# Two transformer layers with three attention units and a 32-expert MoE

A Trainium2 kernel in Tile, and a series of changes to it. Each change is traced through the code, then its result is given.

For each layer, `mixer` walks the list from `steps`: projections, attention units advanced one piece at a time as generators, and `ada` steps that compute modulation columns (`mods`) and gate rows (`gr`). The expert stage then routes tokens, runs 32 experts in a pipelined loop, and handles experts with more tokens than one chunk in a dynamic `For_i` loop. Weights stream on the sync queue through a ring of three slots, joined in the expert stage by five `ring2` slots, in the order that `plan` derives from the same step list. Matmuls accumulate in PSUM, which the vector and scalar engines evacuate. Dependencies follow the order of accesses in the code, and a tile waits for a free slot of its tag at its first write.

## The inputs

The reference program's inputs, by name, type and shape:

~~~text
x: float32 [1, 512, 1024]
c: float32 [1, 1024]
norm1_g: float32 [2, 1024]
norm2_g: float32 [2, 1024]
ada_w: float32 [2, 1024, 6144]
ada_b: float32 [2, 6144]
w_in: float32 [2, 1024, 2844]
b_forget: float32 [2, 4]
cmp_pos_k: float32 [2, 32, 64]
cmp_w1_k: float32 [2, 2048, 128]
cmp_w2_k: float32 [2, 128, 64]
cmp_pos_v: float32 [2, 32, 64]
cmp_w1_v: float32 [2, 2048, 128]
cmp_w2_v: float32 [2, 128, 64]
out_norm_g: float32 [2, 1024]
w_out: float32 [2, 1024, 1024]
router_group_w: float32 [2, 1024, 4]
router_group_b: float32 [2, 4]
router_expert_w: float32 [2, 1024, 32]
router_expert_b: float32 [2, 32]
expert_w1: float32 [2, 32, 1024, 512]
expert_w3: float32 [2, 32, 1024, 512]
expert_w2: float32 [2, 32, 512, 1024]
final_g: float32 [1024]
~~~

## The kernel

This version passes the check below. Parts that the changes do not touch are left out, as marked.

~~~python
import math
from contextlib import ExitStack
import numpy as np
import concourse.bass as bass
import concourse.tile as tile
from concourse import mybir
from concourse.bass import ds
F32 = mybir.dt.float32
F32R = mybir.dt.float32r
BF = mybir.dt.bfloat16
I32 = mybir.dt.int32
AF = mybir.ActivationFunctionType
OP = mybir.AluOpType
AX = mybir.AxisListType.X
PSUM = bass.MemoryType.PSUM
D, S, L = 1024, 512, 2
NE, DE = 32, 512
EPS = 1e-6
NEG = -1e30
NK = D // 128
NT = S // 128
THETA = 500000.0
LOG_EXP = "natural_log_exp_and_others"
C_ID, C_SEL, C_PM, C_VALID, C_COS, C_SIN, C_CCOS, C_CSIN, C_TRI, C_IOTA, C_I16 = (
    0, 128, 129, 130, 131, 643, 1155, 1219, 1283, 1411, 1476)
C_ONE = C_TRI + 127
CF_W = 1492
B_ID, B_CAU, B_STR, B_CMP, B_LT, B_BLK, B_FOX, B_E32 = 0, 128, 256, 384, 512, 640, 768, 1280
CB_W = 1344
S_N1, S_N2, S_ON, S_RB, S_BF, S_PE, S_WR, S_W2K, S_W2V, S_ADA = (
    0, 8, 16, 24, 60, 64, 96, 384, 512, 576)
SM_W = 608
MOD = {"sh1": 0, "sc1": 1, "g1": 2, "sh2": 3, "sc2": 4, "g2": 5}
def constants():
# ... lines 35 to 39 left out
    def tables(pos):
        ang = pos.astype(np.float32)[None, :] * inv[d % 8].astype(np.float32)[:, None]
        c, s = np.cos(ang), np.sin(ang)
        c[d >= 16] = 1.0
        s[d < 8] *= -1
        s[d >= 16] = 0.0
        return c, s
    cf[:, C_COS:C_COS + 512], cf[:, C_SIN:C_SIN + 512] = tables(np.arange(512))
    end = np.tile(np.arange(32) * 16 + 31, 2)
# ... lines 49 to 71 left out
    cb[e, B_E32 + 32 + (e ^ 1)] = 1.0
    return cf, cb
RING, RING2 = 3, 5
BUFS = {"L": 18, "W": 8, "P": 4, "o": 6, "us": 4}
SLOTS = {"ring": RING, "ring2": RING2}
ROT = [i ^ 8 if i < 16 else i for i in range(32)]
UNITS = ("sb", "nsa", "fox")
class K:
    def __init__(self, ctx, tc, a, taps=None, layers=(0, 1), moe=True):
        self.ctx, self.tc, self.nc, self.a = ctx, tc, tc.nc, a
        self.taps = taps or {}
        self.layers, self.moe_on = layers, moe
        self.P = ctx.enter_context(tc.tile_pool(name="persist", bufs=1))
        self.free = {"ring": RING}
        self.pools = {"ring": ctx.enter_context(tc.tile_pool(name="ring", bufs=RING))}
        self.tiles, self.todo = {}, []
        self.flip = 0
        self.plan()
        self.run()
    def steps(self, l):
        first = l == self.layers[0]
        ada = [("ada", l, nm, c) for nm in ("g1", "sh2", "sc2", "g2") for c in range(2)]
        if first and len(self.layers) > 1:
            ada += [("ada", 1, nm, c) for nm in ("sh1", "sc1") for c in range(2)]
        st = [("ada", l, nm, c) for nm in ("sc1", "sh1") for c in range(2)] if first else []
        st += [("ln",), ("v", 2), ("qk", 6), ("qk", 7)]
        rest = self.order()
        n, m, done = len(ada), sum(x[0] not in UNITS for x in rest), 0
        for x in rest:
            st.append(x)
            if x[0] not in UNITS:
                k = n * (done + 1) // m - n * done // m
                done += 1
                st += ada[:k]
                ada = ada[k:]
        return st
    def order(self):
        nsa = lambda pr: [("nsa",)] * 8
        return ([("sb",)] * 9 + [("v", 0), ("qk", 2), ("qk", 3), ("qk", 0), ("cmp",), ("qk", 1), ("wo", (6, 7))]
                + nsa(0) + [("qk", 4)] + nsa(1) + [("qk", 5)] + nsa(2) + [("v", 1)] + nsa(3) + [("nsa",)]
                + [("fox",)] * 9 + [("wo", (0, 1)), ("router",), ("wo", (2, 3, 4)), ("wo", (5,))])
    def plan(self):
        a, t = self.a, self.todo
        for l in self.layers:
            for s in self.steps(l):
                if s[0] == "ada":
                    _, m, nm, c = s
                    col = MOD[nm] * 1024 + c * 512
                    for h in range(2):
                        src = a["ada_w"][m].rearrange("(k p) n -> p k n", p=128)[:, 4 * h:4 * h + 4, col:col + 512]
                        t.append((("ada", m, nm, c, h), src, [128, 4, 512]))
                elif s[0] == "qk":
                    t.append((("wqk", l, s[1]), a["wqk"][l, s[1]], [128, NK, 256]))
                elif s[0] == "v":
                    for h in range(2 if s[1] == 0 else 1):
                        w, n = ((284, 4), (256, 8), (256, 8))[s[1]]
                        t.append((("wv", l, s[1], h), a["wv%d" % s[1]][l, :, n * h:n * h + n, :], [128, n, w]))
                elif s[0] == "cmp":
                    for kv in "kv":
                        src = a["cmp_w1_" + kv][l].rearrange("(m p) n -> p m n", p=128)
                        t.append((("cmp", l, kv), src, [128, 16, 128]))
                elif s[0] == "wo":
                    for k in s[1]:
                        t.append((("wo", l, k), a["w_out"][l, 128 * k:128 * k + 128, :], [128, D]))
            if self.moe_on:
                for e in range(NE):
                    for h in range(2):
                        for w in ("w1", "w3"):
                            src = a["expert_" + w][l, e].rearrange("(k p) n -> p k n", p=128)[:, 4 * h:4 * h + 4, :]
                            t.append(((w, l, e, h), src, [128, 4, 512]))
                    for h in range(2):
                        src = a["expert_w2"][l, e].rearrange("(k p) n -> p k n", p=128)[:, 2 * h:2 * h + 2, :]
                        t.append((("w2", l, e, h), src, [128, 2, 1024]))
        self.next = 0
    def pump(self):
        while self.next < len(self.todo):
# ... lines 148 to 154 left out
            x = self.pools[pool].tile(shape, F32, name="ring_" + "_".join(map(str, key)), tag=pool, bufs=SLOTS[pool])
            self.nc.sync.dma_start(out=x, in_=src)
            self.tiles[key] = x, pool
    def get(self, *key):
        if key not in self.tiles:
            self.pump()
        return self.tiles[key][0]
    def done(self, *key):
        self.free[self.tiles.pop(key)[1]] += 1
        self.pump()
    def tap(self, name, ap):
        if name in self.taps:
            self.nc.sync.dma_start(out=self.taps[name], in_=ap)
    def ev(self, out, in_):
        self.flip ^= 1
        if self.flip:
            self.nc.scalar.copy(out, in_)
        else:
            self.nc.vector.tensor_copy(out, in_)
    def split(self, hi, lo, x, he=None, le=None):
        (he or self.nc.scalar.copy)(hi, x)
        (le or self.nc.vector).tensor_sub(lo, x, hi)
    def t4(self, tag, shape, dt, name):
        return (self.P if tag == "L" else self.M).tile(shape, dt, name=name, tag=tag, bufs=BUFS[tag])
    def bank(self, name="bank"):
        if self.nb == 8:
            tag = "up" if name == "up" else "b"
        else:
            tag = "T" if name in ("T", "Sc", "hn", "lg", "cmp_p", "cmp_q", "cmp_r") else "pj"
        return self.ps.tile([128, 512], F32, name=name, tag=tag, bufs={"b": 6, "up": 2, "T": 2, "pj": 2}[tag])
    def banks2(self, name):
        return self.ps.tile([128, 2, 512], F32, name=name, tag="S", bufs=2)
    def run(self):
        nc, P, a = self.nc, self.P, self.a
        nc.scalar.preload_act_table_set(LOG_EXP)
        self.layer = self.layers[0]
        self.cT = P.tile([128, NK], F32, name="cT")
        nc.gpsimd.dma_start(out=self.cT, in_=a["c"])
        self.x = P.tile([128, NT, D], F32, name="x")
        self.cf = P.tile([128, CF_W], F32, name="cf")
        self.pump()
        nc.gpsimd.dma_start(out=self.x, in_=a["x"].rearrange("(t p) d -> p t d", p=128))
        nc.gpsimd.dma_start(out=self.cf[:, :C_COS], in_=a["cf"][:, :C_COS])
        self.consts()
        self.mods, self.gr, self.sm = {}, {}, {}
        for l in self.layers:
            self.layer = l
            with ExitStack() as c:
                self.M = c.enter_context(self.tc.tile_pool(name=f"mix{l}", bufs=1, reuse_waits="tile"))
                self.ps = c.enter_context(self.tc.tile_pool(name=f"mps{l}", bufs=1, space=PSUM, reuse_waits="tile"))
                self.nb = 4
                self.mixer()
            if self.moe_on:
                with ExitStack() as c:
                    self.M = c.enter_context(self.tc.tile_pool(name=f"moe{l}", bufs=1, reuse_waits="tile"))
                    self.ps = c.enter_context(self.tc.tile_pool(name=f"eps{l}", bufs=1, space=PSUM, reuse_waits="tile"))
                    self.nb = 8
                    self.pools["ring2"], self.free["ring2"] = self.M, RING2
                    self.moe()
                    del self.pools["ring2"], self.free["ring2"]
        self.final()
    def consts(self):
        nc, P, a = self.nc, self.P, self.a
        self.ones_bf = P.tile([128, 128], BF, name="ones_bf")
        nc.vector.memset(self.ones_bf, 1.0)
        self.ident = self.cf[:, C_ID:C_ID + 128]
        self.eps = P.tile([128, 1], F32, name="eps")
        nc.vector.memset(self.eps, EPS)
        e = P.tile([128, NK], F32, name="silu_e")
# ... lines 224 to 227 left out
    def late(self):
        nc, P, a = self.nc, self.P, self.a
        load = lambda out, in_: self.tc.keep_in_program_order(nc.gpsimd.dma_start(out=out, in_=in_))
        self.cbf = P.tile([128, B_BLK], BF, name="cbf")
        self.cr = P.tile([128, CB_W - B_BLK], F32R, name="cr")
        for o, out in ((0, self.cbf), (B_BLK, self.cr)):
            w = out.shape[1]
            cb = self.t4("L", [128, w], F32, "cb")
            load(cb, a["cb"][:, o:o + w])
            nc.vector.tensor_copy(out, cb)
        load(self.cf[:, C_COS:], a["cf"][:, C_COS:])
        for l in self.layers:
            self.smalls(l, load)
    def smalls(self, l, load=None):
        nc = self.nc
        load = load or nc.gpsimd.dma_start
        if l not in self.sm:
            self.sm[l] = self.P.tile([128, SM_W], F32, name=f"sm{l}")
            load(out=self.sm[l], in_=self.a["sm"][l])
            self.gr[l] = self.P.tile([128, 512], F32, name=f"gr{l}")
            for i in range(4):
                load(out=self.gr[l][32 * i:32 * i + 1, :], in_=self.a["adag"][l, i:i + 1, :])
            self.mods[l] = self.P.tile([128, 32], F32, name=f"mods{l}")
    def ada(self, l, nm, c):
        nc = self.nc
        s = self.M.tile([128, 512], F32, name="ada_s", tag="us", bufs=BUFS["us"])
        one = self.cf[:, C_SEL:C_SEL + 1]
        if l == self.layers[0] and nm in ("sh1", "sc1"):
            p = self.bank("ada_p")
            for h in range(2):
                w = self.get("ada", l, nm, c, h)
                for j in range(4):
                    nc.tensor.matmul(p[32 * j:32 * j + 32, :], self.cT[:, 4 * h + j:4 * h + j + 1].to_broadcast([128, 32]),
                                     w[:, j, :], start=h == 0, stop=h == 1, skip_group_check=True,
                                     tile_position=(0, 32 * j))
                self.done("ada", l, nm, c, h)
            nc.scalar.copy(s, p)
        else:
            one = self.cf[:, C_ONE:C_ONE + 1]
            for h in range(2):
                w = self.get("ada", l, nm, c, h)
                for j in range(4):
                    k = self.cT[:, 4 * h + j:4 * h + j + 1]
                    if h == 0 and j == 0:
                        nc.vector.tensor_scalar_mul(s, w[:, j, :], k)
                    else:
                        nc.vector.scalar_tensor_tensor(s, w[:, j, :], k, s, op0=OP.mult, op1=OP.add)
                self.done("ada", l, nm, c, h)
        q = self.bank("ada_q")
        if nm in ("g1", "g2"):
            i = 32 * ({"g1": 0, "g2": 2}[nm] + c)
            nc.tensor.matmul(q, one.to_broadcast([128, 128]), s, start=True, stop=True)
            r = self.gr[l][i:i + 1, :]
            nc.vector.tensor_add(r, r, q[i:i + 1, :])
            return
        i = {"sh1": 0, "sc1": 1, "sh2": 2, "sc2": 3}[nm]
        for j in range(4):
            nc.tensor.matmul(q[:, j:j + 1], s[:, 128 * j:128 * j + 128], one,
                             start=j == 0, stop=j == 3, skip_group_check=True)
        o = 8 * i + 4 * c
        m = self.mods[l][:, o:o + 4]
        nc.vector.tensor_add(m, q[:, :4], self.sm[l][:, S_ADA + o:S_ADA + o + 4])
        if nm[:2] == "sc":
            n = (S_N1 if nm == "sc1" else S_N2) + 4 * c
            nc.vector.scalar_tensor_tensor(m, m, 1.0, self.sm[l][:, n:n + 4], op0=OP.add, op1=OP.mult)
    def gate_rows(self, l, g, out):
        for c in range(2):
            i = 32 * ({"g1": 0, "g2": 2}[g] + c)
            p = self.bank("gb_p")
            self.nc.tensor.matmul(p, self.cf[i:i + 1, C_SEL:C_SEL + 1].to_broadcast([1, 128]), self.gr[l][i:i + 1, :], start=True, stop=True,
                                  tile_position=(i, 0))
            if g == "g1":
                self.ev(out[:, 512 * c:512 * c + 512], p)
            else:
                for b in range(2):
                    self.ev(out[64 * b:64 * b + 64, b ^ c, :], p[64 * b:64 * b + 64, :])
    def rstd(self, t, junk, table=False):
        nc = self.nc
        ss = self.M.tile([128, 2], F32, name="ss", bufs=4)
        nc.scalar.activation(junk, self.x[:, t, :], AF.Square, accum_out=ss[:, 0:1])
        if table:
            self.tc.keep_in_program_order(nc.scalar.preload_act_table_set(LOG_EXP))
        nc.scalar.activation(ss[:, 1:2], ss[:, 0:1], AF.Ln, scale=1.0 / D, bias=self.eps)
        nc.scalar.activation(ss[:, 1:2], ss[:, 1:2], AF.Exp, scale=-0.5)
        return ss[:, 1:2]
    def add_to_x(self, p, t, c):
        x = self.x[:, t, 512 * c:512 * c + 512]
        self.nc.vector.tensor_add(x, x, p)
    def mixer(self):
        l = self.layer
        self.smalls(l)
        self.h, self.Q, self.Kt, self.V, self.O = None, {}, {}, {}, {}
        do = {"ada": self.ada, "wo": self.out_proj, "ln": self.ln1, "qk": self.proj_qk, "v": self.proj_v,
              "cmp": self.compress, "router": self.router}
        gens = {u: getattr(self, u)(l) for u in UNITS}
        for s in self.steps(l):
            if s[0] in UNITS:
                next(gens[s[0]], None)
                continue
            if s == ("qk", 6) and l == self.layers[0]:
                self.late()
            do[s[0]](*s[1:] if s[0] == "ada" else (l,) + s[1:])
    def ln1(self, l):
        nc = self.nc
        n1 = []
        for t in range(NT):
            n = self.t4("P", [128, D], F32, "nrm")
            nc.vector.tensor_scalar_mul(n, self.x[:, t, :], self.rstd(t, n, t == 0))
            n1.append(n)
        self.h = [self.t4("L", [128, 2, 512], F32R, f"h{k}") for k in range(NK)]
        mods = self.mods[l]
        for k in range(NK):
            if k % 2 == 0:
                p = self.banks2("hT_p")
            for t in range(NT):
                nc.tensor.transpose(p[:, k % 2, 128 * t:128 * t + 128], n1[t][:, 128 * k:128 * k + 128], self.ident)
            f = self.us()
            nc.vector.tensor_scalar(f, p[:, k % 2, :], mods[:, 8 + k:9 + k], mods[:, k:k + 1], op0=OP.mult, op1=OP.add)
            self.split(self.h[k][:, 0, :], self.h[k][:, 1, :], f, le=nc.gpsimd if k % 2 else nc.vector)
    def us(self, shape=(128, 512), dt=F32):
        return self.M.tile(list(shape), dt, name="us", bufs=BUFS["us"])
    def proj_qk(self, l, c):
        nc, M = self.nc, self.M
        w = self.get("wqk", l, c)
        kind = ("q", "q", "z", "k", "q", "k", "q", "k")[c]
        if kind == "z":
            self.Z = self.t4("L", [128, 4, 32, 8], F32, "Z")
        pre = self.banks2("pj2") if c >= 6 else None
        for s in range(2):
            parts = []
            for h in range(2):
                wh = self.t4("W", [128, 4, 128], F32R, "wh")
                wl = self.t4("W", [128, 4, 128], F32R, "wl")
                self.split(wh, wl, w[:, 4 * h:4 * h + 4, 128 * s:128 * s + 128], le=nc.gpsimd)
                parts.append((wh, wl))
            p = self.bank("pj") if pre is None else pre[:, s, :]
            for k in range(NK):
                wh, wl = parts[k // 4]
                for i, (x, y) in enumerate(((wh, 0), (wh, 1), (wl, 0))):
                    nc.tensor.matmul(p, x[:, k % 4, :], self.h[k][:, y, :], start=k == 0 and i == 0, stop=k == NK - 1 and i == 2)
            u = self.us()
            if kind == "z":
                nc.scalar.copy(u.rearrange("p (q t) -> p q t", q=2), p.rearrange("p (t q) -> p q t", q=2))
                for g in range(2):
                    z = self.Z[:, 2 * s + g].rearrange("p n m -> p (n m)")
                    for q in range(2):
                        nc.sync.dma_start(out=z[64 * q:64 * q + 64], in_=u[64 * g:64 * g + 64, 256 * q:256 * q + 256])
                continue
            nc.scalar.activation(u, p, AF.Identity, scale=0.125 if kind == "q" else 1.0)
            if c < 4:
                r = self.us()
                nc.vector.stream_shuffle(r, u, ROT)
                nc.gpsimd.tensor_mul(u, u, self.cf[:, C_COS:C_COS + 512])
                nc.vector.tensor_mul(r, r, self.cf[:, C_SIN:C_SIN + 512])
                nc.vector.tensor_add(u, u, r)
            hl = self.t4("L", [128, 2, 512], F32R, f"{kind}{c}{s}")
            self.split(hl[:, 0, :], hl[:, 1, :], u)
            if kind == "q":
                self.Q[c, s] = hl
            else:
                self.Kt[c, s] = hl
        self.done("wqk", l, c)
    def proj_v(self, l, g):
        nc, M = self.nc, self.M
        W = 284 if g == 0 else 256
        if g == 0:
            v = M.tile([128, NT, W], F32, name="v0")
        else:
            v = self.t4("L", [128, NT, W], F32, f"v{g}")
        parts = []
        for h in range(2 if g == 0 else 1):
            w = self.get("wv", l, g, h)
            for j in range(0, w.shape[1], 2):
                wh = self.t4("W", [128, 2, W], F32R, "vh")
                wl = self.t4("W", [128, 2, W], F32R, "vl")
                self.split(wh, wl, w[:, j:j + 2, :], le=nc.gpsimd)
                parts.append((wh, wl))
            self.done("wv", l, g, h)
        step = NT if g == 2 else 2
        for tt in range(0, NT, step):
            if g == 2:
                acc = [x[:, b, :] for x in (self.banks2("pv"), self.banks2("pv")) for b in range(2)]
            else:
                acc = [self.bank("pv") for _ in range(2)]
            for k in range(NK):
                wh, wl = parts[k // 2]
                for t in range(tt, tt + step):
                    for i, (x, y) in enumerate(((0, wh), (1, wh), (0, wl))):
                        nc.tensor.matmul(acc[t - tt][:, :W], self.h[k][:, x, 128 * t:128 * t + 128], y[:, k % 2, :],
                                         start=k == 0 and i == 0, stop=k == NK - 1 and i == 2)
            for t in range(tt, tt + step):
                self.ev(v[:, t, :], acc[t - tt][:, :W])
        self.V[g] = v
        if g == 0:
            self.gp1 = M.tile([128, NT, 24], F32, name="gp1")
# ... lines 423 to 426 left out
    def forget(self, l):
        nc, M = self.nc, self.M
        f = M.tile([128, NT, 4], F32, name="fx")
        nc.vector.tensor_add(f, self.V[0][:, :, 280:284], self.sm[l][:, None, S_BF:S_BF + 4].to_broadcast([128, NT, 4]))
        e = M.tile([128, NT, 4], F32, name="fe")
        nc.vector.scalar_tensor_tensor(e, f, -1.0, f, op0=OP.mult, op1=OP.min)
        nc.scalar.activation(e, e, AF.Exp)
        nc.scalar.activation(e, e, AF.Ln, bias=1.0)
        nc.vector.tensor_scalar(f, f, -1.0, 0.0, op0=OP.mult, op1=OP.max)
        nc.vector.tensor_add(f, f, e)
        p = self.bank("fsum")
        for t in range(NT):
            if t < NT - 1:
                n = 512 - 128 * (t + 1)
                nc.tensor.matmul(p[0:4, 128 * (t + 1):512], f[:, t, :], self.cf[:, C_ONE:C_ONE + 1].to_broadcast([128, n]),
                                 start=t == 0, stop=False, skip_group_check=True)
            nc.tensor.matmul(p[0:4, 128 * t:128 * t + 128], f[:, t, :], self.cf[:, C_TRI:C_TRI + 128],
                             start=False, stop=True, skip_group_check=True)
        self.fr = M.tile([128, 512], F32R, name="fr")
        nc.vector.memset(self.fr.bitcast(F32), 0.0)
# ... lines 447 to 449 left out
    def compress(self, l):
        nc, M, sm = self.nc, self.M, self.sm[l]
        X = [self.t4("L", [128, 4, 8, 32], F32, f"X{h}") for h in range(2)]
# ... lines 453 to 461 left out
        for m in range(8):
            for h in range(2):
                for c in range(4):
                    nc.tensor.matmul(p[32 * c:32 * c + 32, 0:128], X[h][:, c, m, :], w[c // 2][:, 8 * h + m, :],
                                     start=m == 0 and h == 0, stop=m == 7 and h == 1, skip_group_check=True,
                                     tile_position=(0, 32 * c))
        for kv in "kv":
            self.done("cmp", l, kv)
        e = M.tile([128, 128], F32, name="cmp_e")
        nc.scalar.activation(e, p[:, :128], AF.Exp, scale=-1.0)
        nc.vector.tensor_scalar_add(e, e, 1.0)
        nc.vector.reciprocal(e, e)
        nc.vector.tensor_mul(e, e, p[:, :128])
        q = self.bank("cmp_q")
        nc.tensor.transpose(q[:, :128], e, self.ident)
        h = M.tile([128, 128], F32, name="cmp_h")
        nc.vector.tensor_copy(h, q[:, :128])
        h4 = self.us((128, 2, 4, 32))
        for g in range(2):
            nc.vector.tensor_copy(h4[:, g], h[:, None, 64 + 32 * g:96 + 32 * g].to_broadcast([128, 4, 32]))
        r = self.bank("cmp_r")
        nc.tensor.matmul(r[:, 0:64], sm[:, S_W2K:S_W2K + 128], h[:, 0:64], start=True, stop=True)
        for g in range(2):
            nc.tensor.matmul(r[:, 64 + 64 * g:128 + 64 * g],
                             h4[:, g].rearrange("p a n -> p (a n)"),
                             sm[:, S_W2V:S_W2V + 64], start=False, stop=True, skip_group_check=True)
        u = M.tile([128, 64], F32, name="cmp_u")
        nc.scalar.copy(u, r[:, 0:64])
        self.cv = M.tile([128, 2, 64], F32, name="cv")
        nc.vector.tensor_copy(self.cv, r[:, 64:192].rearrange("p (g d) -> p g d", g=2))
        rot = M.tile([128, 64], F32, name="cmp_rot")
# ... lines 493 to 496 left out
        self.ck = M.tile([128, 2, 64], F32R, name="ck")
        nc.vector.memset(self.ck.bitcast(F32), 0.0)
        for g in range(2):
            r, c = slice(64 * g, 64 * g + 64), slice(32 * g, 32 * g + 32)
            self.split(self.ck[r, 0, c], self.ck[r, 1, c], u[r, c])
        self.tap("ck", self.ck)
        self.tap("cv", self.cv)
# ... lines 504 to 517 left out
    def transposed(self, p, i):
        pt = self.bank("T")
        n = 128 * (i + 1)
        for kt in range(i + 1):
            self.nc.tensor.transpose(pt[:, 128 * kt:128 * kt + 128], p[:, 128 * kt:128 * kt + 128], self.ident)
        o = self.M.tile([128, 512], F32, name="PT", bufs=4)
        self.ev(o[:, :n], pt[:, :n])
        return o
    def softmax(self, s, i, gate=None):
        nc, M = self.nc, self.M
        n = 128 * (i + 1)
        m = M.tile([128, 4], F32, name="sm_m", bufs=4)
# ... lines 530 to 538 left out
        return p
    def units(self, us, score, out):
        pend = None
        for u in us:
# ... lines 543 to 549 left out
    def weighted(self, s, p, i, v):
        pts = [self.transposed(p[:, b, :], i) for b in range(2)]
        for kt in range(i + 1):
            for b in range(2):
                self.nc.tensor.matmul(s[64 * b:64 * b + 64, 0, 0:128], v(kt, b), pts[b][:, 128 * kt:128 * kt + 128],
                                      start=kt == 0, stop=kt == i, skip_group_check=True, tile_position=(0, 64 * b))
        return s[:, 0, 0:128]
    def nsa(self, l):
        nc, M = self.nc, self.M
        cmp, o = {}, {}
        def score(s, pr, i, j):
            if pr % 2 == 0 and j == 0:
                cmp[i] = self.nsa_cmp(pr, i)
            self.scores(s, i, self.Q[pr // 2, pr % 2], self.Kt[3, j], B_CAU)
            g = 6 * pr + 1 + j
            return self.softmax(s, i, self.gp1[:, i, g:g + 4:3])
        def out(s, p, pr, i, j):
# ... lines 567 to 569 left out
            O = self.weighted(s, p, i, lambda kt, b: self.V[0][:, kt, 128 * j + 64 * b:128 * j + 64 * b + 64])
# ... lines 571 to 581 left out
    def nsa_cmp(self, pr, i):
# ... lines 583 to 593 left out
        m = M.tile([128, 8], F32, name="cm", bufs=2)
        nc.vector.tensor_reduce(m[:, 0:4], s3, AX, OP.max)
        p = M.tile([128, 4, 32], F32, name="cp", bufs=2)
# ... lines 597 to 606 left out
        o = M.tile([128, 128], F32, name="cpt", bufs=5)
        nc.vector.tensor_copy(o, t[:, :128])
        return o
    def pair_out(self, c):
        o = {}
        def out(s, p, pr, i):
            if i == 0:
                o[0] = self.o32()
            v = self.V[1 if c == 4 else 2]
            O = self.weighted(s, p, i, lambda kt, b: v[:, kt, 128 * pr + 64 * b:128 * pr + 64 * b + 64])
            self.nc.scalar.copy(o[0][:, 128 * i:128 * i + 128], O)
            if i == NT - 1:
                self.head_norm(o[0], c + pr)
        return out
    def fox(self, l):
        def score(s, pr, i):
            self.scores(s, i, self.Q[4, pr], self.Kt[5, pr], B_CAU, fox=2 * pr)
            return self.softmax(s, i)
        return self.units([(pr, i) for pr in range(2) for i in range(NT)], score, self.pair_out(4))
# ... lines 626 to 644 left out
    def o32(self):
        return self.t4("o", [128, 512], F32, "o32")
    def head_norm(self, o, pr):
        nc, M = self.nc, self.M
        sq = M.tile([128, 512], F32, name="PT", bufs=4)
# ... lines 650 to 691 left out
    def out_tile(self, t, c, oh, parts):
        nc = self.nc
        p = self.bank("po")
        for n, k in enumerate(oh):
            for i, (x, y) in enumerate(((0, 0), (1, 0), (0, 1))):
                nc.tensor.matmul(p, oh[k][:, x, 128 * t:128 * t + 128], parts[k, c][y], start=n == 0 and i == 0,
                                 stop=n == len(oh) - 1 and i == 2)
        self.add_to_x(p, t, c)
# ... lines 700 to 709 left out
    def moe(self):
        l = self.layer
        self.route(l, self.lo)
        self.experts(l, self.nh, self.nl)
    def moe_in(self, t):
        nc, M, sm = self.nc, self.M, self.sm[self.layer]
        if t == 0:
            self.nh, self.nl = [], []
            self.lo = self.P.tile([128, NT, 36], F32, name="lo")
# ... lines 719 to 736 left out
    def first(self, oh, d, n):
        nc = self.nc
        nc.vector.scalar_tensor_tensor(oh, d, 0.0, self.desc[:, None, :n].to_broadcast([128, NT, n]),
                                       op0=OP.is_equal, op1=OP.mult)
        c = self.M.tile([128, NT, 1], F32, name="fm", bufs=2)
        nc.vector.tensor_reduce(c, oh, AX, OP.max)
        nc.vector.tensor_tensor(oh, oh, c.to_broadcast([128, NT, n]), op=OP.is_equal)
    def less_max(self, out, x, n, m):
        self.nc.vector.tensor_reduce(m, x, AX, OP.max)
        self.nc.vector.tensor_sub(out, x, m.to_broadcast([128, NT, n]))
    def route(self, l, lo):
        nc, M, cf = self.nc, self.M, self.cf
        sc = lambda name, *shape: M.tile([128] + list(shape), F32, name=name)
# ... lines 750 to 767 left out
        sel = M.tile([128, NT, 32], BF, name="selb")
# ... lines 769 to 796 left out
    def places(self):
        nc, M = self.nc, self.M
        q = self.bank("rankT")
        for t in range(NT):
            nc.tensor.transpose(q[0:32, 128 * t:128 * t + 128], self.rank[:, t, :], self.ident)
        self.rankT = M.tile([32, 512], F32R, name="rankT")
        nc.vector.tensor_copy(self.rankT, q[0:32, :])
    def chunks(self):
        nc, M, cf, cnt = self.nc, self.M, self.cf, self.cnt
        sc = lambda name, *shape: M.tile([128] + list(shape), F32, name=name)
        thr = sc("thr", 7)
        nc.vector.tensor_scalar_mul(thr, cf[:, C_IOTA + 1:C_IOTA + 8], 64.0)
        gt = M.tile([128, 32, 7], F32, name="gt", tag="us", bufs=BUFS["us"])
        nc.vector.tensor_tensor(gt, cnt[:, :, None].to_broadcast([128, 32, 7]), thr[:, None, :].to_broadcast([128, 32, 7]),
                                op=OP.is_gt)
        ex = sc("ex", 32)
        nc.vector.tensor_reduce(ex, gt, AX, OP.add)
        end = sc("end", 32)
        one = sc("one", 32)
        nc.vector.memset(one, 1.0)
        nc.vector.tensor_tensor_scan(end, one, ex, 0.0, OP.mult, OP.add)
        le = M.tile([128, 16, 32], F32, name="le", tag="us", bufs=BUFS["us"])
        i16 = cf[:, C_I16:C_I16 + 16]
        nc.vector.tensor_tensor(le, end[:, None, :].to_broadcast([128, 16, 32]), i16[:, :, None].to_broadcast([128, 16, 32]),
                                op=OP.is_le)
        ce, cs = sc("ce", 16), sc("cs", 16)
        nc.vector.tensor_reduce(ce, le, AX, OP.add)
        nc.vector.tensor_mul(le, le, ex[:, None, :].to_broadcast([128, 16, 32]))
        nc.vector.tensor_reduce(cs, le, AX, OP.add)
        nc.vector.tensor_sub(cs, i16, cs)
        self.cbase = sc("cbase", 16)
        nc.vector.tensor_scalar(self.cbase, cs, 64.0, 65.0, op0=OP.mult, op1=OP.add)
        nc.vector.tensor_scalar_min(ce, ce, 31.0)
        self.ci = M.tile([128, 17], I32, name="ci")
        nc.vector.tensor_copy(self.ci[:, 0:16], ce)
        nc.vector.tensor_copy(self.ci[:, 16:17], end[:, 31:32])
    def experts(self, l, nh, nl):
        nc, M = self.nc, self.M
        mods = self.mods[l][:, 16:32]
        G, XE, SC, U, F, H, Y = {}, {}, {}, {}, {}, {}, {}
        def onehot(q):
            G[q] = self.t4("L", [128, NT, 4, 64], F32R, "G")
            for t in range(NT):
                nc.vector.tensor_tensor(G[q][:, t], self.rank[:, t, 4 * q:4 * q + 4, None].to_broadcast([128, 4, 64]),
                                        self.cf[:, None, C_IOTA + 1:C_IOTA + 65].to_broadcast([128, 4, 64]), op=OP.is_equal)
        def weights(q):
# ... lines 843 to 848 left out
            SC[q] = M.tile([128, 4], F32, name="wsc", bufs=2)
# ... lines 850 to 862 left out
        def up(e, hs=(0, 1)):
# ... lines 864 to 876 left out
            if 1 in hs:
                F[e] = M.tile([128, 512], F32, name="F", bufs=2)
                nc.scalar.activation(F[e], p, AF.Copy, scale=SC[q][:, j:j + 1])
        def act(e):
            p = self.bank("fT")
            for f in range(4):
                nc.tensor.transpose(p[:, 128 * f:128 * f + 128], F[e][:, 128 * f:128 * f + 128], self.ident)
            p3 = p.rearrange("p (f s) -> p f s", f=4)
            s = M.tile([128, 4, 64], F32, name="sil", bufs=2)
            nc.scalar.activation(s, p3[:, :, 0:64], AF.Silu)
            H[e] = M.tile([128, 4, 64], F32, name="hT", bufs=2)
            nc.vector.tensor_mul(H[e], s, p3[:, :, 64:128])
        def down(e):
            p = self.bank("down")
            pr, o = divmod(e, 2)
            if o == 0:
                Y[pr] = [self.t4("L", [128, 2, 512], F32R, nm) for nm in ("Yh", "Yl")]
            for h in range(2):
                w = self.get("w2", l, e, h)
                for ff in range(2):
                    f = 2 * h + ff
                    for b in range(2):
                        c = b ^ o
                        nc.tensor.matmul(p[64 * b:64 * b + 64, :], H[e][:, f, :], w[:, ff, 512 * c:512 * c + 512],
                                         start=f == 0, stop=f == 3, skip_group_check=True, tile_position=(0, 64 * b))
                self.done("w2", l, e, h)
            y = M.tile([128, 512], F32, name="us", bufs=BUFS["us"])
            nc.vector.tensor_mul(y, p, self.gb[:, o, :])
            for b in range(2):
                r, c = slice(64 * b, 64 * b + 64), b ^ o
                self.split(Y[pr][0][r, c, :], Y[pr][1][r, c, :], y[r, :])
        def scatter(pr):
            e = 2 * pr
            st = []
            for c in range(2):
                p = self.bank("sb")
                o = B_E32 - B_BLK + 32 * c + e
                w = M.tile([32, 2, 64], F32R, name="rsel", bufs=2)
                nc.vector.tensor_copy(w, self.cr[0:32, o:o + 2, None].to_broadcast([32, 2, 64]))
                nc.tensor.matmul(p, w.rearrange("p a b -> p (a b)"), self.rankT, start=True, stop=True)
                s = M.tile([128, 512], F32R, name="S", bufs=4)
                nc.vector.tensor_scalar(s, p, self.cf[:, C_PM:C_PM + 1], None, op0=OP.is_equal)
                st.append(s)
            for t in range(NT):
                for c in range(2):
                    p = self.bank("sc")
                    for j in range(2):
                        nc.tensor.matmul(p, st[c][:, 128 * t:128 * t + 128], Y[pr][j][:, c, :], start=j == 0, stop=j == 1)
                    self.add_to_x(p, t, c)
# ... lines 926 to 932 left out
        for e in range(NE):
            q, j = divmod(e, 4)
            if e:
                up(e)
            if j == 0 and q < 7:
                onehot(q + 1)
            if e:
# ... lines 940 to 945 left out
            if e == 0:
                self.places()
                self.gb = M.tile([128, 2, 512], F32, name="gb2")
                self.gate_rows(l, "g2", self.gb)
            if e == 3:
                self.chunks()
            if e >= 2 and e % 2 == 0:
                scatter(e // 2 - 1)
        down(NE - 1)
        scatter(NE // 2 - 1)
        self.overflow(l, nh, nl)
        self.tap("x2", self.x)
    def overflow(self, l, nh, nl):
        nc, M, a = self.nc, self.M, self.a
        mods = self.mods[l][:, 16:32]
        n = nc.values_load(self.ci[0:1, 16:17], min_val=0, max_val=15)
        with self.tc.For_i(0, n, 1) as i:
            e = nc.values_load(self.ci[0:1, ds(i, 1)], engines=[mybir.EngineType.SP, mybir.EngineType.DVE],
                               min_val=0, max_val=31)
            r = M.tile([128, NT, 2], F32, name="ov_r")
            nc.vector.tensor_scalar(r[:, :, 0:1], self.rank[:, :, ds(e, 1)], self.cbase[:, ds(i, 1)], None, op0=OP.subtract)
            nc.vector.tensor_copy(r[:, :, 1:2], self.wt[:, :, ds(e, 1)])
            G = self.t4("L", [128, NT, 2, 64], F32R, "ov_G")
            for t in range(NT):
                nc.vector.tensor_tensor(G[:, t], r[:, t, 0:1, None].to_broadcast([128, 2, 64]),
                                        self.cf[:, None, C_IOTA:C_IOTA + 64].to_broadcast([128, 2, 64]), op=OP.is_equal)
            p = self.bank("wc")
            for t in range(NT):
                nc.tensor.matmul(p[64:128, 0:1], G[:, t, 0, :].bitcast(F32), r[:, t, 1:2], start=t == 0, stop=t == NT - 1,
                                 tile_position=(0, 64))
            sc = M.tile([128, 4], F32, name="wsc", bufs=2)
            nc.vector.memset(sc[0:64, 0:1], 1.0)
            nc.vector.tensor_copy(sc[64:128, 0:1], p[64:128, 0:1])
            xe = M.tile([128, NK, 64], F32, name="ov_x", tag="F", bufs=2)
            for k in range(NK):
                p = self.bank("xg")
                for t in range(NT):
                    for j, x in enumerate((nh, nl)):
                        nc.tensor.matmul(p[:, 0:64], x[t][:, 128 * k:128 * k + 128], G[:, t, 0, :],
                                         start=t == 0 and j == 0, stop=t == NT - 1 and j == 1)
                nc.scalar.activation(xe[:, k, :], p[:, 0:64], AF.Identity, scale=mods[:, 8 + k:9 + k], bias=mods[:, k:k + 1])
            p = self.bank("up")
            for h in range(2):
                for b, x in enumerate(("expert_w1", "expert_w3")):
                    w = M.tile([128, 4, 512], F32, name="ov_w", tag="ring2", bufs=RING2)
                    src = a[x][l][ds(e, 1)].rearrange("o (k p) n -> p (o k) n", p=128)
                    nc.sync.dma_start(out=w, in_=src[:, 4 * h:4 * h + 4, :])
                    for kk in range(4):
                        k = 4 * h + kk
                        nc.tensor.matmul(p[64 * b:64 * b + 64, :], xe[:, k, :], w[:, kk, :], start=k == 0, stop=k == 7,
                                         skip_group_check=True, tile_position=(0, 64 * b))
            f = M.tile([128, 512], F32, name="F", bufs=2)
            nc.scalar.activation(f, p, AF.Copy, scale=sc[:, 0:1])
            p = self.bank("fT")
            for k in range(4):
                nc.tensor.transpose(p[:, 128 * k:128 * k + 128], f[:, 128 * k:128 * k + 128], self.ident)
            p3 = p.rearrange("p (f s) -> p f s", f=4)
            s = M.tile([128, 4, 64], F32, name="sil", bufs=2)
            nc.scalar.activation(s, p3[:, :, 0:64], AF.Silu)
            hT = M.tile([128, 4, 64], F32, name="hT", bufs=2)
            nc.vector.tensor_mul(hT, s, p3[:, :, 64:128])
            p = self.bank("down")
            for h in range(2):
                w = M.tile([128, 2, 1024], F32, name="ov_w", tag="ring2", bufs=RING2)
                src = a["expert_w2"][l][ds(e, 1)].rearrange("o (k p) n -> p (o k) n", p=128)
                nc.sync.dma_start(out=w, in_=src[:, 2 * h:2 * h + 2, :])
                for ff in range(2):
                    k = 2 * h + ff
                    for b in range(2):
                        nc.tensor.matmul(p[64 * b:64 * b + 64, :], hT[:, k, :], w[:, ff, 512 * b:512 * b + 512],
                                         start=k == 0, stop=k == 3, skip_group_check=True, tile_position=(0, 64 * b))
            y = M.tile([128, 512], F32, name="ov_y", tag="F", bufs=2)
            nc.vector.tensor_mul(y, p, self.gb[:, 0, :])
            p = self.bank("ST")
            for t in range(NT):
                nc.tensor.transpose(p[:, 128 * t:128 * t + 128], G[:, t].rearrange("p a s -> p (a s)").bitcast(F32), self.ident)
            st = M.tile([128, 512], F32, name="ov_st", tag="us", bufs=BUFS["us"])
            nc.vector.tensor_copy(st, p)
            for t in range(NT):
                for c in range(2):
                    r = slice(64 * c, 64 * c + 64)
                    p = self.bank("sc")
                    nc.tensor.matmul(p, st[r, 128 * t:128 * t + 128], y[r, :], start=True, stop=True, tile_position=(64 * c, 0))
                    self.add_to_x(p, t, c)
    def final(self):
        nc = self.nc
        with self.tc.tile_pool(name="fin", bufs=1, reuse_waits="tile") as self.M:
            fg = self.M.tile([128, D], F32, name="fg")
            nc.gpsimd.dma_start(out=fg, in_=self.a["fg"])
            for t in range(NT):
                o = self.M.tile([128, D], F32, name="fo", bufs=4)
                r = self.rstd(t, o, t == 0)
                nc.vector.scalar_tensor_tensor(o, self.x[:, t, :], r, fg, op0=OP.mult, op1=OP.mult)
                nc.sync.dma_start(out=self.a["out"][128 * t:128 * t + 128, :], in_=o)
def layout(i):
    g = {k: np.asarray(v) for k, v in i.items()}
    cf, cb = constants()
    r = {"x": g["x"].reshape(S, D), "c": np.ascontiguousarray(g["c"].reshape(NK, 128).T), "cf": cf, "cb": cb}
    for n in ("ada_w", "expert_w1", "expert_w3", "expert_w2", "cmp_w1_k", "cmp_w1_v"):
        r[n] = g[n]
# ... lines 1046 to 1074 left out
def kernel(**inputs):
# ... lines 1076 to 1079 left out
    for name, v in layout(inputs).items():
        arrays["in_" + name] = v
        args[name] = nc.dram_tensor("in_" + name, v.shape, F32, kind="ExternalInput").ap()
    args["out"] = nc.dram_tensor("out_x", (S, D), F32, kind="ExternalOutput").ap()
# ... lines 1084 to 1088 left out
~~~

## The check

Each version is built for the chip and then run in the instruction-level simulator with its race detector on. The run must end, and the outputs must be finite and agree with the reference within bounds. A version can fail by a data race (a PSUM bank conflict among them), a semaphore race, a deadlock, NaN or inf, wrong values, a read of memory that it has not written, or a refusal by the build. The simulator fills memory that was never written with NaN and refuses most reads of bytes that still belong to an earlier tile. Tile gives a tile its slot at its first write; tiles of one tag take their slots in the order in which the code first writes them, while other ready work may be reordered; a deadlock over slots is found when the kernel is built.

## Change 1, to the kernel above

~~~diff
--- before.py
+++ after.py
@@ -75,6 +75,7 @@
 BUFS = {"L": 18, "W": 8, "P": 4, "o": 6, "us": 4}
 SLOTS = {"ring": RING, "ring2": RING2}
 ROT = [i ^ 8 if i < 16 else i for i in range(32)]
+ADA = (0, 50)
 UNITS = ("sb", "nsa", "fox")
 class K:
     def __init__(self, ctx, tc, a, taps=None, layers=(0, 1), moe=True):
@@ -85,6 +86,7 @@
         self.free = {"ring": RING}
         self.pools = {"ring": ctx.enter_context(tc.tile_pool(name="ring", bufs=RING))}
         self.tiles, self.todo = {}, []
+        self.pend = None
         self.flip = 0
         self.plan()
         self.run()
@@ -96,15 +98,13 @@
         st = [("ada", l, nm, c) for nm in ("sc1", "sh1") for c in range(2)] if first else []
         st += [("ln",), ("v", 2), ("qk", 6), ("qk", 7)]
         rest = self.order()
-        n, m, done = len(ada), sum(x[0] not in UNITS for x in rest), 0
-        for x in rest:
+        at = [round(ADA[0] + (ADA[1] - ADA[0]) * i / len(ada)) for i in range(len(ada))]
+        for i, x in enumerate(rest):
             st.append(x)
-            if x[0] not in UNITS:
-                k = n * (done + 1) // m - n * done // m
-                done += 1
-                st += ada[:k]
-                ada = ada[k:]
-        return st
+            while at and at[0] <= i:
+                st.append(ada.pop(0))
+                at.pop(0)
+        return st + ada
     def order(self):
         nsa = lambda pr: [("nsa",)] * 8
         return ([("sb",)] * 9 + [("v", 0), ("qk", 2), ("qk", 3), ("qk", 0), ("cmp",), ("qk", 1), ("wo", (6, 7))]
@@ -250,7 +250,8 @@
             self.mods[l] = self.P.tile([128, 32], F32, name=f"mods{l}")
     def ada(self, l, nm, c):
         nc = self.nc
-        s = self.M.tile([128, 512], F32, name="ada_s", tag="us", bufs=BUFS["us"])
+        self.ada_flush()
+        s = self.M.tile([128, 512], F32, name="ada_s")
         one = self.cf[:, C_SEL:C_SEL + 1]
         if l == self.layers[0] and nm in ("sh1", "sc1"):
             p = self.bank("ada_p")
@@ -273,6 +274,16 @@
                     else:
                         nc.vector.scalar_tensor_tensor(s, w[:, j, :], k, s, op0=OP.mult, op1=OP.add)
                 self.done("ada", l, nm, c, h)
+        if nm in ("sh1", "sc1") and l == self.layers[0]:
+            self.ada_sum(l, nm, c, s, one)
+        else:
+            self.pend = l, nm, c, s, one
+    def ada_flush(self):
+        if self.pend:
+            self.ada_sum(*self.pend)
+            self.pend = None
+    def ada_sum(self, l, nm, c, s, one):
+        nc = self.nc
         q = self.bank("ada_q")
         if nm in ("g1", "g2"):
             i = 32 * ({"g1": 0, "g2": 2}[nm] + c)
@@ -320,13 +331,21 @@
         do = {"ada": self.ada, "wo": self.out_proj, "ln": self.ln1, "qk": self.proj_qk, "v": self.proj_v,
               "cmp": self.compress, "router": self.router}
         gens = {u: getattr(self, u)(l) for u in UNITS}
+        wait = 0
         for s in self.steps(l):
             if s[0] in UNITS:
+                if wait < 2:
+                    wait += 1
+                    if wait == 2:
+                        self.ada_flush()
                 next(gens[s[0]], None)
                 continue
             if s == ("qk", 6) and l == self.layers[0]:
                 self.late()
             do[s[0]](*s[1:] if s[0] == "ada" else (l,) + s[1:])
+            if s[0] == "ada":
+                wait = 0
+        self.ada_flush()
     def ln1(self, l):
         nc = self.nc
         n1 = []
@@ -467,14 +486,14 @@
                                      tile_position=(0, 32 * c))
         for kv in "kv":
             self.done("cmp", l, kv)
-        e = M.tile([128, 128], F32, name="cmp_e")
+        e = M.tile([128, 128], F32, name="cmp_e", tag="cp", bufs=2)
         nc.scalar.activation(e, p[:, :128], AF.Exp, scale=-1.0)
         nc.vector.tensor_scalar_add(e, e, 1.0)
         nc.vector.reciprocal(e, e)
         nc.vector.tensor_mul(e, e, p[:, :128])
         q = self.bank("cmp_q")
         nc.tensor.transpose(q[:, :128], e, self.ident)
-        h = M.tile([128, 128], F32, name="cmp_h")
+        h = M.tile([128, 128], F32, name="cmp_h", tag="cp", bufs=2)
         nc.vector.tensor_copy(h, q[:, :128])
         h4 = self.us((128, 2, 4, 32))
         for g in range(2):
~~~

The change spreads the `ada` steps over the mixer by index, gives `ada_s` its own tag, defers most column sums through `self.pend` and `ada_flush`, and lets `cmp_e` and `cmp_h` share tag `cp`. Two things are to be checked: whether every deferred `ada_sum` is issued before its `mods` or `gr` entries are read, and whether two `cp` slots cover `cmp_e`, `cmp_h` and the tiles of `nsa_cmp`.

In the first layer `at` is `round(50 * i / 12)`, so the deferred steps stand after indices 0, 4, 8, 12, 17, 21, 25, 29, 33, 38, 42 and 46 of `rest`. In the second layer eight entries stand after 0, 6, 12, 19, 25, 31, 38 and 44. A sum is issued by the next `ada`, whose first call is `self.ada_flush()`, or at the second unit after it. The `g1` rows are summed by index 8, ahead of `("wo", (6, 7))` at 15. The `sc2` columns are summed by index 34, ahead of `("router",)` at 62. The next layer's `sc1` is summed at 48, inside the first `mixer` call. Each sum precedes its reader.

`cmp_e` and `cmp_h` are `[128, 128]` F32, 512 bytes per partition, equal to the `[128, 4, 32]` tile of `nsa_cmp`, and all ask for `bufs=2`. The transpose into `q` reads `cmp_e`. The `h4` copies and the first `r` matmul read `h`. These stand in `compress`, at index 13, while `nsa_cmp` is reached from index 16 on. A later `cp` tile waits only on earlier instructions.

Verdict: it passes the check.

Result: the version passed the check.

## Change 2, on top of change 1

~~~diff
--- before.py
+++ after.py
@@ -95,7 +95,7 @@
         ada = [("ada", l, nm, c) for nm in ("g1", "sh2", "sc2", "g2") for c in range(2)]
         if first and len(self.layers) > 1:
             ada += [("ada", 1, nm, c) for nm in ("sh1", "sc1") for c in range(2)]
-        st = [("ada", l, nm, c) for nm in ("sc1", "sh1") for c in range(2)] if first else []
+        st = [("ada", l, nm, c) for c in range(2) for nm in ("sc1", "sh1")] if first else []
         st += [("ln",), ("v", 2), ("qk", 6), ("qk", 7)]
         rest = self.order()
         at = [round(ADA[0] + (ADA[1] - ADA[0]) * i / len(ada)) for i in range(len(ada))]
@@ -348,21 +348,34 @@
         self.ada_flush()
     def ln1(self, l):
         nc = self.nc
-        n1 = []
-        for t in range(NT):
-            n = self.t4("P", [128, D], F32, "nrm")
-            nc.vector.tensor_scalar_mul(n, self.x[:, t, :], self.rstd(t, n, t == 0))
-            n1.append(n)
+        first = l == self.layers[0]
+        mods = self.mods[l]
+        n1 = {}
         self.h = [self.t4("L", [128, 2, 512], F32R, f"h{k}") for k in range(NK)]
-        mods = self.mods[l]
-        for k in range(NK):
-            if k % 2 == 0:
-                p = self.banks2("hT_p")
-            for t in range(NT):
-                nc.tensor.transpose(p[:, k % 2, 128 * t:128 * t + 128], n1[t][:, 128 * k:128 * k + 128], self.ident)
-            f = self.us()
-            nc.vector.tensor_scalar(f, p[:, k % 2, :], mods[:, 8 + k:9 + k], mods[:, k:k + 1], op0=OP.mult, op1=OP.add)
-            self.split(self.h[k][:, 0, :], self.h[k][:, 1, :], f, le=nc.gpsimd if k % 2 else nc.vector)
+        def norm(pr):
+            for t in (2 * pr, 2 * pr + 1):
+                n1[t] = self.t4("P", [128, D], F32, "nrm")
+                nc.vector.tensor_scalar_mul(n1[t], self.x[:, t, :], self.rstd(t, n1[t], t == 0))
+        def turn(pr, kh):
+            p = self.banks2("hT_p").rearrange("p a (b c) -> p (a b) c", b=2)
+            for k in range(4):
+                for t in range(2):
+                    nc.tensor.transpose(p[:, k, 128 * t:128 * t + 128],
+                                        n1[2 * pr + t][:, 512 * kh + 128 * k:512 * kh + 128 * k + 128], self.ident)
+            r = slice(256 * pr, 256 * pr + 256)
+            for k in range(4):
+                kk = 4 * kh + k
+                f = self.us((128, 256))
+                nc.vector.tensor_scalar(f, p[:, k, :], mods[:, 8 + kk:9 + kk], mods[:, kk:kk + 1], op0=OP.mult, op1=OP.add)
+                h = self.h[kk]
+                self.split(h[:, 0, r], h[:, 1, r], f, le=nc.gpsimd if k % 2 else nc.vector)
+        for i in range(2):
+            if not first:
+                norm(i)
+            for j in range(2):
+                if first and i == 0:
+                    norm(j)
+                turn(*((j, i) if first else (i, j)))
     def us(self, shape=(128, 512), dt=F32):
         return self.M.tile(list(shape), dt, name="us", bufs=BUFS["us"])
     def proj_qk(self, l, c):
@@ -422,10 +435,10 @@
                 self.split(wh, wl, w[:, j:j + 2, :], le=nc.gpsimd)
                 parts.append((wh, wl))
             self.done("wv", l, g, h)
-        step = NT if g == 2 else 2
+        step = NT if g == 2 and l == self.layers[0] else 2
         for tt in range(0, NT, step):
             if g == 2:
-                acc = [x[:, b, :] for x in (self.banks2("pv"), self.banks2("pv")) for b in range(2)]
+                acc = [x[:, b, :] for x in [self.banks2("pv") for _ in range(step // 2)] for b in range(2)]
             else:
                 acc = [self.bank("pv") for _ in range(2)]
             for k in range(NK):
~~~

The change interleaves the first `ada` steps by column half, rebuilds `ln1` from `norm` and `turn` on token pairs, and has the later layer's `proj_v` for group 2 take two tiles at a time. Two things are to be checked: whether the `turn` calls fill every part of `self.h` from written `n1` tiles and `mods` columns, and whether the two `S` slots of `banks2` are released for each new request.

The four `ada` steps ahead of `("ln",)` sum directly, so columns 0 to 15 of the first layer's `mods` are written before `ln1`. Those of the second layer are summed by index 48 of the first `mixer`. The first layer runs `norm(0)`, `turn(0, 0)`, `norm(1)`, `turn(1, 0)`, `turn(0, 1)`, `turn(1, 1)`. The second runs `norm(i)` before `turn(i, 0)` and `turn(i, 1)`. Every `turn` follows the `norm` of its pair, and the four `P` slots hold all four `n1` tiles. Four calls of four `kk` each write 256 of 512 tokens, which fills eight `self.h` tiles in both planes.

Each `turn` takes one `S` tile, and the four `tensor_scalar` instructions of the same call are its last readers. The first layer's `proj_v` takes two pairs in its single pass. The second layer has `step` 2, so one pair serves two accumulators per pass, and `self.ev` reads them before the next request. At most two `S` tiles are live, and each wait is on earlier code.

Verdict: it passes the check.

Result: the version passed the check.

## Change 3, on top of change 1

~~~diff
--- before.py
+++ after.py
@@ -343,9 +343,8 @@
             if s == ("qk", 6) and l == self.layers[0]:
                 self.late()
             do[s[0]](*s[1:] if s[0] == "ada" else (l,) + s[1:])
-            if s[0] == "ada":
-                wait = 0
-        self.ada_flush()
+            if s[0] != "ada":
+                self.ada_flush()
     def ln1(self, l):
         nc = self.nc
         n1 = []
~~~

The change calls `ada_flush` after every mixer step that is neither an `ada` nor a unit, and drops the `wait` reset and the closing flush. Two things are to be checked: whether the last `self.pend` of each layer is summed before `mixer` returns, and whether each deferred sum is issued ahead of the step that reads its `mods` or `gr` entries.

Without the reset, `wait` fires only at the second unit of each `mixer`. The other flushes are the start of `ada` and the end of each step that is neither `ada` nor unit. In the first layer the last deferred step, the second layer's `sc1` with `c` 1, stands after index 46. In the second layer the last is `g2` with `c` 1, after index 44. Both are summed after `("wo", (0, 1))` at 61, inside the same `mixer` call and while pool `M` is open.

The first layer's `g1` halves are summed at index 1 and by the `ada` after 8. The second layer's are summed at index 1 and after `("v", 0)` at 9. All precede `("wo", (6, 7))` at 15. The last half of `sc2` is summed after `("qk", 4)` at 24 in the first layer and after `("qk", 5)` at 33 in the second, ahead of `("router",)` at 62. `gate_rows` for `g2` runs in `experts`, and the second layer's `ln1` in the next `mixer` call. Every reader follows its sum.

Verdict: it passes the check.

Result: the version passed the check.

## Change 4, on top of change 1

~~~diff
--- before.py
+++ after.py
@@ -250,7 +250,6 @@
             self.mods[l] = self.P.tile([128, 32], F32, name=f"mods{l}")
     def ada(self, l, nm, c):
         nc = self.nc
-        self.ada_flush()
         s = self.M.tile([128, 512], F32, name="ada_s")
         one = self.cf[:, C_SEL:C_SEL + 1]
         if l == self.layers[0] and nm in ("sh1", "sc1"):
~~~

The change removes the `ada_flush` call at the start of `ada`, leaving the flush after two units and the one at the end of `mixer`. Two things are to be checked: whether the single `ada_s` slot is released before the next `ada` writes it, and whether every `self.pend` reaches `ada_sum` before a later `ada` replaces it.

The pool has `bufs=1`, so `ada_s` has one slot. A deferred `ada` writes it with eight vector instructions, and a sum adds one group of matmul reads. A tile whose sum is never issued has no reader outside those eight instructions, so it is released after its eighth write. The slot comes free in either case.

In the first layer `sh2` with `c` 0 stands after index 8 and `sh2` with `c` 1 after index 12. Indices 9 to 12 are `("v", 0)`, `("qk", 2)`, `("qk", 3)` and `("qk", 0)`, none of them a unit, so `wait` stays 0 and nothing flushes. The second `ada` then executes `self.pend = l, nm, c, s, one` over the unsummed entry.

That entry would have filled `o = 8 * 2 + 0`, columns 16 to 19 of `mods0`. `smalls` creates `mods0` without loading it, and only `ada_sum` writes it. These columns are the first half of the second shift, the ones `overflow` passes as `mods[:, k:k + 1]`. A reader of them meets memory that nothing has written.

Verdict: it reads memory that it has not written, or goes out of bounds.

Result: the version read memory that it had not written, or went out of bounds.

~~~text
RuntimeError: Attempt to read data for sbuf tensor mods0_96 (id: 17) accessed memory that's uninitialized
~~~

## Change 5, on top of change 1

~~~diff
--- before.py
+++ after.py
@@ -331,13 +331,8 @@
         do = {"ada": self.ada, "wo": self.out_proj, "ln": self.ln1, "qk": self.proj_qk, "v": self.proj_v,
               "cmp": self.compress, "router": self.router}
         gens = {u: getattr(self, u)(l) for u in UNITS}
-        wait = 0
         for s in self.steps(l):
             if s[0] in UNITS:
-                if wait < 2:
-                    wait += 1
-                    if wait == 2:
-                        self.ada_flush()
                 next(gens[s[0]], None)
                 continue
             if s == ("qk", 6) and l == self.layers[0]:
~~~

The change removes the flush made at the second unit after an `ada`, so a pending sum is issued by the next `ada` or at the end of `mixer`. Two things are to be checked: whether each sum still precedes the `out_proj`, `router`, `ln1` or `gate_rows` that reads its result, and whether the single `ada_s` slot is released before its next first write.

A pending sum is now issued at the start of the next `ada` or by the last line of `mixer`. In the first layer `g1` with `c` 1 stands after index 4 and is summed at 8. In the second layer it stands after 6 and is summed at 12. Both precede `("wo", (6, 7))` at 15. `sc2` with `c` 1 stands after 21 and 31, and is summed at 25 and 38, ahead of `("router",)` at 62. The second layer's `sc1` with `c` 1, after index 46, is summed as the first `mixer` closes, before the second layer's `ln1`. The second layer's `g2` with `c` 1, after 44, is summed at the end of its own `mixer`, before `gate_rows` in `experts`. No reader comes ahead of its sum.

`ada` calls `self.ada_flush()` before it makes `s`. The matmuls that read the old `ada_s` therefore stand ahead of the new tile's first write. The one slot is released by earlier code, and the closing flush lies inside the `with ExitStack()` that owns the pool.

Verdict: it passes the check.

Result: the version passed the check.

## Change 6, on top of change 2

~~~diff
--- before.py
+++ after.py
@@ -331,13 +331,8 @@
         do = {"ada": self.ada, "wo": self.out_proj, "ln": self.ln1, "qk": self.proj_qk, "v": self.proj_v,
               "cmp": self.compress, "router": self.router}
         gens = {u: getattr(self, u)(l) for u in UNITS}
-        wait = 0
         for s in self.steps(l):
             if s[0] in UNITS:
-                if wait < 2:
-                    wait += 1
-                    if wait == 2:
-                        self.ada_flush()
                 next(gens[s[0]], None)
                 continue
             if s == ("qk", 6) and l == self.layers[0]:
~~~

The change removes the unit-driven flush from `mixer`, leaving `ada_flush` at the start of each `ada` and at the end. Two things are to be checked: whether the sums for the second layer's `sh1` and `sc1` are issued before its `ln1` reads `mods`, and whether every other pending sum precedes the `out_proj`, `router` or `gate_rows` that uses it.

The second layer's `sh1` and `sc1` are computed in the first layer's `mixer`, after indices 33, 38, 42 and 46. The first three are summed at the start of the `ada` that follows, and the fourth by the `self.ada_flush()` that ends `mixer`. The second layer's `ln1` runs in the next `mixer` call, where `turn` reads `mods[:, 8 + kk:9 + kk]` and `mods[:, kk:kk + 1]`. All sixteen columns are written ahead of it in the code, so the reads are ordered after the sums.

`g1` with `c` 1 stands after 4 in the first layer and 6 in the second, and is summed at 8 and 12, before `("wo", (6, 7))` at 15. `sc2` with `c` 1 stands after 21 and 31 and is summed at 25 and 38, before `("router",)` at 62. `g2` with `c` 1 stands after 29 and 44; the first is summed at 33 and the second at the end of `mixer`. `gate_rows` for `g2` runs in `experts`, after `mixer` has returned. Each sum comes first.

Verdict: it passes the check.

Result: the version passed the check.
